# A change to a kernel

A Trainium2 kernel in raw Bass. Each change is traced through the code before it is run; then its result is given, and at the end why.

## The inputs

From the reference program:

~~~python
D_MODEL = 2048
BATCH = 1
SEQ = 512
DEPTH = 1
CHUNK = 64
SSM_WIDTH = D_MODEL // 2
SSM_GROUP = 16
N_SSM_GROUPS = SSM_WIDTH // SSM_GROUP
SSM_STATE = 64
DT_MIN = 1e-3
DT_MAX = 1e-1
HEAD_DIM = 64
N_HEADS = (D_MODEL // 2) // HEAD_DIM
N_KV_HEADS = max(1, N_HEADS // 8)
Q_PER_KV = N_HEADS // N_KV_HEADS
ATTN_WIDTH = N_HEADS * HEAD_DIM
KV_WIDTH = N_KV_HEADS * HEAD_DIM
WINDOW = 128
WINDOW_CHUNKS = WINDOW // CHUNK
KEY_BLOCK = WINDOW_CHUNKS * CHUNK
D_FF = -(-8 * D_MODEL // (3 * 256)) * 256
OFF_U = 0
OFF_Q = OFF_U + SSM_WIDTH
OFF_K = OFF_Q + ATTN_WIDTH
OFF_V = OFF_K + KV_WIDTH
OFF_GA = OFF_V + KV_WIDTH
OFF_GB = OFF_GA + D_MODEL
IN_WIDTH = OFF_GB + D_MODEL
RMS_EPS = 1e-6
NEG_INF = -1e30
kernel_name = 'hybrid_s5_swa_sink_chunk_encoder'
_drawn_inputs = setup_inputs
def setup_inputs(seed: int = 0) -> dict:
    key = jax.random.key(seed)
    ks = jax.random.split(key, 24)
    f32 = jnp.float32
    def nrm(k, shape, scale):
        return jax.random.normal(k, shape, f32) * scale
    nl, g, p, c = DEPTH, N_SSM_GROUPS, SSM_STATE, SSM_GROUP
    n_idx = jnp.arange(p, dtype=f32)
    return {
        'x': nrm(ks[0], (BATCH, SEQ, D_MODEL), 1.0),
        'norm1_g': 1.0 + nrm(ks[1], (nl, D_MODEL), 0.01),
        'w_in': nrm(ks[2], (nl, D_MODEL, IN_WIDTH), D_MODEL ** -0.5),
        'lam_re': -0.5 + nrm(ks[3], (nl, g, p), 0.01),
        'lam_im': math.pi * n_idx + nrm(ks[4], (nl, g, p), 0.01),
        'log_dt': jax.random.uniform(ks[5], (nl, g), f32, math.log(DT_MIN), math.log(DT_MAX)),
        'b_re': nrm(ks[6], (nl, g, p, c), c ** -0.5),
        'b_im': nrm(ks[7], (nl, g, p, c), c ** -0.5),
        'c_re': nrm(ks[8], (nl, g, c, p), p ** -0.5),
        'c_im': nrm(ks[9], (nl, g, c, p), p ** -0.5),
        'd_skip': nrm(ks[10], (nl, g, c), 1.0),
        'w_glu': nrm(ks[11], (nl, SSM_WIDTH, SSM_WIDTH), SSM_WIDTH ** -0.5),
        'b_glu': nrm(ks[12], (nl, SSM_WIDTH), 0.01),
        'sinks': nrm(ks[13], (nl, N_HEADS), 1.0),
        'w_a': nrm(ks[14], (nl, SSM_WIDTH, D_MODEL), SSM_WIDTH ** -0.5),
        'w_b': nrm(ks[15], (nl, ATTN_WIDTH, D_MODEL), ATTN_WIDTH ** -0.5),
        'w_o': nrm(ks[16], (nl, D_MODEL, D_MODEL), D_MODEL ** -0.5),
        'norm2_g': 1.0 + nrm(ks[17], (nl, D_MODEL), 0.01),
        'w_gate': nrm(ks[18], (nl, D_MODEL, D_FF), D_MODEL ** -0.5),
        'w_up': nrm(ks[19], (nl, D_MODEL, D_FF), D_MODEL ** -0.5),
        'w_down': nrm(ks[20], (nl, D_FF, D_MODEL), D_FF ** -0.5),
        'normf_g': 1.0 + nrm(ks[21], (D_MODEL,), 0.01),
    }
def setup_inputs(seed=0):
    import zlib
    import numpy as np
    out = dict(_drawn_inputs(seed))
    spreads = {}
    factors = {'norm1_g': 8.0,
     'lam_re': 64.0,
     'b_re': 2.934,
     'b_im': 2.974,
     'c_re': 2.954,
     'c_im': 2.958,
     'b_glu': 60.434,
     'sinks': 3.484,
     'norm2_g': 31.38,
     'normf_g': 30.548}
    for name, (base, spread) in spreads.items():
        noise = np.random.default_rng([zlib.crc32(name.encode()), seed]).standard_normal(out[name].shape)
        drawn = base * np.exp(spread * noise) if base else spread * noise
        out[name] = __import__('jax').numpy.asarray(drawn.astype(out[name].dtype))
    for name, factor in factors.items():
        out[name] = (out[name] * factor).astype(out[name].dtype)
    return out
~~~

## The kernel

This version passes the check below. Parts that the changes do not touch are left out, as marked.

~~~python
import math
from contextlib import ExitStack
import numpy as np
import concourse.bass as bass
from concourse import mybir
F32 = mybir.dt.float32
F32R = mybir.dt.float32r
ACT = mybir.ActivationFunctionType
ALU = mybir.AluOpType
AX = mybir.AxisListType
P = 128
D = 2048
T = 512
TT = T // P
KT = D // P
HALF = 1024
HT = HALF // P
IN_W = 6400
OFF_Q, OFF_K, OFF_V, OFF_GATE = 1024, 2048, 2176, 2304
DFF = 5632
UNIT = KT * P
NG, GC, NS = 64, 16, 64
L = 8
# ... lines 24 to 31 stand in the diff
DK = [4, 4, 3]
NB = D // 512
EPS = 1e-6
NEG = -1e30
GELU_C = math.sqrt(2.0 / math.pi)
# ... lines 37 to 40 left out
U_GATE = 18
U_GLU = 50
U_AB = 54
U_O = 70
U_FF = 86
FB_UNITS = 2 * FT + NB * len(DK)
U_END = U_FF + FB * FB_UNITS
class Chain:
    def __init__(self, eng, sem):
        self.eng, self.sem, self.base, self.n, self.saved = eng, sem, 0, 0, []
    def __call__(self, ins):
        ins.then_inc(self.sem, 1)
        self.n += 1
        self.eng.wait_ge(self.sem, self.base + self.n)
    def enter(self, j, per):
        self.saved.append(self.base + self.n)
        self.base, self.n = self.saved[-1] + j * per, 0
    def leave(self, times, per):
        assert self.n == per, (self.n, per)
        self.base, self.n = self.saved.pop() + times * per, 0
def build(nc, x, norm1_g, w_in, lam_re, lam_im, log_dt, b_re, b_im, c_re, c_im, d_skip, w_glu, b_glu,
# ... lines 62 to 64 left out
    with ctx:
        base = -(-nc.sbuf_base // 32) * 32
        end = nc.sbuf_usable_end
        def at(name, shape, kb, dt=F32):
            off = base + int(kb * 1024)
            assert off + 4 * int(np.prod(shape[1:])) <= end, name
            return nc.alloc_sbuf_tensor_at(name, shape, dt, offset=off)
        def sem(name):
            return ctx.enter_context(nc.semaphore(name))
        raw = at("raw", [P, 2, UNIT], 0)
        w_hi = at("w_hi", [P, 2, UNIT], 16, F32R)
        w_lo = at("w_lo", [P, 2, UNIT], 32, F32R)
        act_hi = at("act_hi", [P, KT, T], 48, F32R)
        act_lo = at("act_lo", [P, KT, T], 80, F32R)
        ident = at("ident", [P, P], 112)
        vec_t = at("vec_t", [P, 48], 112.5)
# ... lines 81 to 83 left out
        sink_raw = at("sink_raw", [P, 2 * PAIRS], 112.9375)
        row_max = at("row_max", [P, PAIRS], 112.8125)
        neg_max = at("neg_max", [P, PAIRS], 112.84375)
# ... lines 87 to 94 stand in the diff
        q_t = at("q_t", [P, PAIRS, T], A)
        cout = at("cout", [P, 2, GB, L + 1, GC], A + 16)
        tmp = at("tmp", [P, GB * (L + 1) * GC], A + 25)
        bb_pad = at("bb_pad", [P, 2, GB, 2 * GC], A + 29.5)
# ... lines 99 to 105 left out
        state = at("state", [P, M, 2, GP], A + 32)
        b_sb = at("b_sb", [P, 2, GP, GC], A + 48)
        c_sb = at("c_sb", [P, 2, GP, GC], A + 52)
# ... lines 109 to 114 stand in the diff
        dt_r = at("dt_r", [GP, 2], A + 92)
        bin_t = at("bin_t", [P, 2, GB, P], A + 60)
        k_row = at("k_row", [GP, GB, KPAD], A + 68)
        u2 = at("u2", [P, 2 * GB, M], A + 76)
        u_p = at("u_p", [P, 2, L, M], A + 80)
        b_in = at("b_in", [P, 2, GB, L, GC], A + 84)
# ... lines 121 to 124 left out
        cy = at("cy", [P, 2, GB, P], A + 64)
        toe = at("toe", [P, 2 * GB, P], A + 72)
        u2y = at("u2y", [P, 2 * GB, M], A + 80)
        y_sb = at("y_sb", [P, 2, GB, M], A + 84)
        st_c = at("st_c", [P, 2, GB, M], A + 88)
# ... lines 130 to 133 left out
        zz = at("zz", [P, HT, T], A + 64)
        y_in = at("y_in", [P, 2, T], A + 80)
        u_in = at("u_in", [P, 2, T], A + 84)
        g_v = at("g_v", [P, 2, T], A + 88)
# ... lines 138 to 145 left out
        bank = [ctx.enter_context(nc.psum_tensor(f"bank{i}", [P, 512], F32)) for i in range(8)]
# ... lines 147 to 149 left out
        units_done = sem("units_done")
        read_out = sem("read_out")
# ... lines 152 to 162 left out
        vec_ready = sem("vec_ready")
        powers_ready = sem("powers_ready")
        tab_c, tab_b = sem("tab_c"), sem("tab_b")
        bint_done, bint_ready = sem("bint_done"), sem("bint_ready")
        k_done, krow_ready, krow_zero = sem("k_done"), sem("krow_ready"), sem("krow_zero")
        u_stored, u2_here, tab_stored = sem("u_stored"), sem("u2_here"), sem("tab_stored")
# ... lines 169 to 174 left out
        ytab_here, st_staged = sem("ytab_here"), sem("st_staged")
        y_done, y_ev, y_stored = sem("y_done"), sem("y_ev"), sem("y_stored")
        yin_here = [sem("yin_here0"), sem("yin_here1")]
        y_arg, y_tanh, zz_ready = sem("y_arg"), sem("y_tanh"), sem("zz_ready")
        zhi_ready, zlo_ready = sem("zhi_ready"), sem("zlo_ready")
# ... lines 180 to 193 left out
        win_v, glu_v, wa_v, wb_v = k_rows(w_in), k_rows(w_glu), k_rows(w_a), k_rows(w_b)
        wo_v, wg_v, wu_v, wd_v = k_rows(w_o), k_rows(w_gate), k_rows(w_up), k_rows(w_down)
        x_v = x[0].rearrange("(t p) n -> p t n", p=P)
        out_v = out[0].rearrange("(t p) n -> p t n", p=P)
        def slot(tile, p, width):
            return tile[:, p, :].rearrange("p (k n) -> p k n", n=width)
# ... lines 200 to 207 stand in the diff
                sp.dma_start(xt[:, t, :], x_v[:, t, :]).then_inc(x_here[t], 16)
            def load(u, p, src, dst, first=False):
                if not first:
                    sp.wait_ge(lo_ready, u - 1)
                sp.dma_start(dst, src).then_inc(raw_here[p], 16)
            def load_in(b, first=False):
                cols = [b * P, b * P + NBLK * P, b * (2 * P) + OFF_Q, b * (2 * P) + (OFF_Q + P)]
                for i, c in enumerate(cols):
                    load(4 * b + i, i % 2, win_v[:, :, bass.ds(c, P)], slot(raw, i % 2, P), first=first and i < 2)
            load_in(0, True)
            with sp.Fori(1, NBLK) as b:
# ... lines 219 to 228 stand in the diff
                for i in range(2):
                    cols = bass.ds(j * (2 * P) + i * P, P)
                    load(U_AB + 2 * j + i, i, wa_v[:, :, cols], slot(raw, i, P)[:, 0:HT])
                    sp.dma_start(slot(raw, i, P)[:, HT:KT], wb_v[:, :, cols]).then_inc(raw_here[i], 16)
            with sp.Fori(0, NB) as n:
# ... lines 234 to 247 left out
            sp.wait_ge(out_st, 16 * TT)
        @block.gpsimd
        def _(pool):
# ... lines 251 to 262 left out
            for i, w in enumerate((c_re, c_im)):
                for h in range(2):
                    pool.dma_start(par[:, 2 + i].rearrange("g a (c h p) -> g (a c) h p", h=2, p=NS)[:, :, h],
                                   w[0, GP * h:GP * h + GP]).then_inc(par_here, 16)
            pool.wait_ge(par_out, 4)
            pool.memset(k_row[:, :, 0:7 * GC], 0.0).then_inc(krow_zero, 1)
            with pool.Fori(0, NBLK) as b:
                for i in range(2):
                    pool.wait_ge(read_out, 4 * b + (i + 3))
# ... lines 272 to 278 stand in the diff
                                   u_s[b, :, L - 1 - r, :].rearrange("(j c) m -> c j m", c=GC)).then_inc(u2_here, 16)
                pool.wait_ge(tab_c, b + 1)
                apart(pool)
                pool.dma_start(cout_s[b].rearrange("p r g (l c) -> p (r g) (l c)", c=GC),
                               cout[:, :, :, 1:, :].rearrange("p r g l c -> p (r g) (l c)")).then_inc(tab_stored, 16)
                pool.wait_ge(krow_ready, 2 * b + 2)
                apart(pool)
                for h in range(2):
# ... lines 287 to 328 stand in the diff
            for i in range(2):
                for e in range(2):
                    pool.dma_start(gate_in[:, i, e, :], gate_s[16 * e + i]).then_inc(gin_here[i], 16)
            with pool.Fori(1, 8) as j:
# ... lines 333 to 337 left out
            pool.wait_ge(units_done, 2 + U_O)
# ... lines 339 to 342 left out
        def _(act):
            run = nc.scalar.activation
            def hi(q, p, here, n=UNIT):
                act.wait_ge(raw_here[p], here)
                act.wait_ge(units_done, 2 * q + (p + 1))
                run(w_hi[:, p, 0:n], raw[:, p, 0:n], ACT.Copy).then_inc(hi_ready, 1)
            def unit_done(q, p):
                act.wait_ge(units_done, 2 * q + (p + 3))
            def norm(src, dst, g0, c):
# ... lines 352 to 357 left out
                for t in (0, 1):
                    run(dst[:, t, :], src[:, t, :], ACT.Copy, scale=stat[:, 3, t:t + 1]).then_inc(xn_ready, 1)
# ... lines 360 to 363 left out
            def roots(c):
                act.wait_ge(var_ready, c + 1)
                run(stat[:, 2, :], stat[:, 1, :], ACT.Sqrt).then_inc(root_ready, 1)
                act.wait_ge(rstd_ready, c + 1)
            act.wait_ge(dt_here, 48)
            run(dt_r[:, :], dt_r[:, :], ACT.Exp).then_inc(dt_exp, 1)
            act.wait_ge(mag_arg, 1)
            run(lam[:, 2], lam[:, 2], ACT.Exp).then_inc(mag_ready, 1)
            act.wait_ge(ang_ready, 1)
            run(lam[:, 5], lam[:, 4], ACT.Sin, scale=0.5)
            run(lam[:, 6], lam[:, 4], ACT.Sin).then_inc(sin_ready, 1)
            act.wait_ge(vec_ready, 1)
            run(b_half[:, :], vec_t[:, 40:48], ACT.Copy, scale=0.5).then_inc(read_out, 2)
            norm(xt, xt, 0, 0)
            hi(0, 0, arrived(0, 0))
            def mixer_inputs(b, first):
                def step(i):
                    hi(2 * b + (i + 1) // 2, (i + 1) % 2, arrived(2 * b + (i + 1) // 2, 0))
                    unit_done(2 * b + i // 2, i % 2)
                for i in range(2):
# ... lines 384 to 389 stand in the diff
                        bank[2 + e][:, :].rearrange("p (g w) -> p g w", w=P), ACT.Copy).then_inc(bint_ready, 1)
                act.wait_ge(k_done, b + 1)
                if first:
                    act.wait_ge(krow_zero, 1)
                else:
                    act.wait_ge(tab_stored, 48 * b)
# ... lines 396 to 409 stand in the diff
            hi(8, 1, arrived(8, 1))
            unit_done(8, 0)
            act.wait_ge(pads, 1)
            run(k_pad[0:64, 0, CH:], bank[0][0:64, :], ACT.Copy).then_inc(kv_ev, 1)
            run(k_pad[64:P, 1, CH:], bank[0][64:P, :], ACT.Copy).then_inc(read_out, 1)
            act.wait_ge(kv_ev, 1)
            act.wait_ge(read_out, U_KV + 3)
            act.dma_start(k_pad[64:P, 0, CH:], k_pad[0:64, 0, CH:]).then_inc(kv_dup, 16)
            act.dma_start(k_pad[0:64, 1, CH:], k_pad[64:P, 1, CH:]).then_inc(kv_dup, 16)
            act.dma_start(bias[:, :, :], alibi_c[:, :, :]).then_inc(bias_here, 16)
# ... lines 420 to 435 stand in the diff
                act.wait_ge(neg_ready, n + 1)
                for j in range(PAIRS):
                    run(prob[:, j, :], score[:, j, :], ACT.Exp, bias=neg_max[:, j:j + 1], accum_out=den[:, j:j + 1])
                run(sink_e[:, :], sink_e[:, :], ACT.Exp).then_inc(exps, 1)
                gate(1)
                if y is not None:
                    y_part(y, 0)
                gate(2)
                for e in range(2):
                    act.wait_ge(pt_done, 2 * n + (e + 1))
                    run(prob_t[:, 4 * e:4 * e + 4, :], bank[4 + e][:, :].rearrange("p (j w) -> p j w", w=P), ACT.Copy
                        ).then_inc(pt_ready, 1)
                if y is not None:
                    y_part(y, 1)
                    act.wait_ge(y_ev, 2 * y + 2)
                    for t in range(L):
                        act.dma_start(y_s[y, :, t, :].rearrange("(j c) m -> c j m", c=GC),
                                      y_sb[16 * t:16 * t + 16].rearrange("p h g m -> p (h g) m")
                                      ).then_inc(y_stored, 16)
                gate(3)
            def y_part(b, h):
# ... lines 457 to 481 stand in the diff
                    if i > 0:
                        act.wait_ge(yalo_ready, n - 1)
                    run(g_v[:, e, :], bank[2 * e + i % 2][:, :], ACT.Tanh, scale=0.5, bias=b_half[:, n:n + 1]
                        ).then_inc(read_out if e else glu_t, 1)
                for e in range(2):
                    n = 2 * i + e
                    act.wait_ge(glu_m, n + 1)
                    run(ya_hi[:, n, :], g_v[:, e, :], ACT.Copy, scale=0.25).then_inc(yahi_ready, 1)
            def merge(j, last=False):
                q = U_AB // 2 + j
                for i in range(2):
# ... lines 493 to 499 left out
                    run(act_hi[:, 2 * j + i, :], mrg[:, i, :], ACT.Copy, scale=0.5).then_inc(mhi_ready, 1)
# ... lines 501 to 544 left out
        def _(dve):
            v = nc.vector
            own = Chain(dve, dve_own)
            def lo(u, p, n=UNIT):
                dve.wait_ge(hi_ready, u + 1)
                v.tensor_tensor(w_lo[:, p, 0:n], raw[:, p, 0:n], w_hi[:, p, 0:n].bitcast(F32), ALU.subtract
                                ).then_inc(lo_ready, 1)
# ... lines 552 to 571 left out
            for h in range(2):
                ins = v.tensor_scalar(lam[:, 2, h], lam[:, 0, h], dt_r[:, h:h + 1], None, ALU.mult)
# ... lines 574 to 591 left out
            for out_, (i0, i1), (i2, i3), op in ((10, (3, 0), (9, 1), ALU.add), (11, (9, 0), (3, 1), ALU.subtract)):
# ... lines 593 to 595 left out
                ins = v.tensor_tensor(lam[:, out_], lam[:, 7], lam[:, 12], ALU.mult)
# ... lines 597 to 605 left out
            for i in range(4):
                dst = (b_sb if i < 2 else c_sb)[:, i % 2]
                v.tensor_copy(dst.rearrange("p g c -> p c g"), bank[i][:, :].rearrange("p (c g) -> p c g", g=GP)
                              ).then_inc(par_out, 1)
            dve.wait_ge(vec_ready, 1)
# ... lines 611 to 617 left out
            def times(dst, n, xs, ys):
# ... lines 619 to 625 left out
                own(v.tensor_tensor(part(dst, 0), part(dst, 0), t, ALU.subtract))
                own(v.tensor_tensor(t, part(xs, 1), one(0), ALU.mult))
                own(v.tensor_tensor(part(dst, 1), part(xs, 0), one(1), ALU.mult))
                own(v.tensor_tensor(part(dst, 1), part(dst, 1), t, ALU.add))
            times(2, 1, 1, 1)
# ... lines 631 to 639 stand in the diff
            t0 = tmp[:, 0:GP * GC].rearrange("p (g c) -> p g c", c=GC)
            t1 = tmp[:, GP * GC:2 * GP * GC].rearrange("p (g c) -> p g c", c=GC)
# ... lines 642 to 648 left out
            def tables(b, first):
                def blk(tile, r):
                    return tile[:, r, bass.ds(b * GB, GB), :]
                def pw(r, l0, n):
                    return powers[:, l0:l0 + n, r, bass.ds(b * GB, GB)].rearrange("p l g -> p g l")
                def product(out_, a, ar, pr, n, l0):
                    shape = [P, GB, n, GC]
                    return v.tensor_tensor(out_, blk(a, ar).unsqueeze(2).to_broadcast(shape),
# ... lines 657 to 663 stand in the diff
                    rows = slice(64 * h, 64 * h + 64)
                    for r in range(2):
                        v.tensor_copy(bb_pad[rows, r, :, GC * h:GC * h + GC], b_sb[rows, r, bass.ds(b * GB, GB), :])
                ct = tmp[:, :].rearrange("p (g l c) -> p g l c", l=L + 1, c=GC)
                own(product(ct, c_sb, 1, 1, L + 1, 0))
# ... lines 669 to 672 left out
                v.scalar_tensor_tensor(cout[:, 1].rearrange("p g l c -> p (g l c)"),
                                       cout[:, 1].rearrange("p g l c -> p (g l c)"), -1.0, tmp[:, :],
                                       ALU.mult, ALU.subtract).then_inc(tab_c, 1)
# ... lines 676 to 683 left out
                v.tensor_tensor(b_in[:, 1], b_in[:, 1], bt, ALU.add).then_inc(tab_b, 1)
# ... lines 685 to 692 left out
            dve.wait_ge(units_done, 2 + U_KV)
            dve.wait_ge(tab_stored, 16 * 3 * NBLK)
            v.memset(v_t[:, 0:CH], 0.0)
            v.memset(k_pad[:, :, 0:CH], 0.0).then_inc(pads, 1)
            lo(U_KV + 2, 0)
# ... lines 698 to 709 stand in the diff
                                        bank[2 + e][:, :].rearrange("p (j w) -> p j w", w=KEYS),
                                        bias[:, 4 * e:4 * e + 4, :], ALU.add))
                if first:
                    own(v.memset(score[:, :, 0:CH], NEG))
                own(v.tensor_reduce(row_max[:, :], score[:, :, :], AX.X, ALU.max))
# ... lines 715 to 767 stand in the diff
                        dve.wait_ge(glu_t, i + 1)
                    else:
                        dve.wait_ge(read_out, u + 3)
                    v.scalar_tensor_tensor(g_v[:, e, :], g_v[:, e, :], 1.0, zz[:, n, :], ALU.add, ALU.mult
                                           ).then_inc(glu_m, 1)
                for e in range(2):
                    n = 2 * i + e
                    dve.wait_ge(yahi_ready, n + 1)
                    v.scalar_tensor_tensor(ya_lo[:, n, :], g_v[:, e, :], 0.25, ya_hi[:, n, :].bitcast(F32),
                                           ALU.mult, ALU.subtract).then_inc(yalo_ready, 1)
            with dve.Fori(0, 8) as j:
                own.enter(j, 2)
                for i in range(2):
# ... lines 781 to 783 left out
                    dve.wait_ge(units_done, u + 3)
                    own(v.scalar_tensor_tensor(mrg[:, i, :], gate_in[:, i, 0, :], 1.0, bank[i][:, :],
                                               ALU.add, ALU.mult))
                    v.scalar_tensor_tensor(gate_in[:, i, 1, :], gate_in[:, i, 1, :], 1.0, bank[2 + i][:, :],
                                           ALU.add, ALU.mult).then_inc(read_out, 1)
                    dve.wait_ge(read_out, u + 3)
                    v.tensor_tensor(mrg[:, i, :], mrg[:, i, :], gate_in[:, i, 1, :], ALU.add).then_inc(mrg_ready, 1)
# ... lines 791 to 813 left out
            def ff_block(f, last=False):
                u0 = f * FB_UNITS + U_FF
# ... lines 816 to 852 left out
        def _(pe):
# ... lines 854 to 860 left out
            def tile_unit(u, p, out_):
                unit_here(u)
                for k in range(KT):
                    ins = three(out_, slot(w_hi, p, P)[:, k], slot(w_lo, p, P)[:, k], act_hi[:, k], act_lo[:, k],
                                k == 0, k == KT - 1)
                ins.then_inc(units_done, 1)
            def in_unit(u, p):
                pe.wait_ge(read_out, u + 1)
                tile_unit(u, p, bank[p][:, :])
            def norm(src, c):
                pe.wait_ge(xn_ready, TT * (c + 1))
                for k in range(KT):
# ... lines 873 to 876 left out
                    for t in range(TT):
                        ins = nc.tensor.transpose(bank[k % 8][:, t * P:(t + 1) * P], src[:, t, k * P:(k + 1) * P],
                                                  ident[:, :])
                    ins.then_inc(tr_done, 1)
            pe.wait_ge(const_here, 96)
            nc.tensor.transpose(bank[7][:, 0:48], vec_raw[:, :], ident[0:48, 0:48]).then_inc(units_done, 2)
            pe.wait_ge(par_here, 96)
            for i in range(4):
                for c in range(GC):
                    if i < 2:
                        src = par[:, i].rearrange("g h (p c) -> g (h p) c", c=GC)[:, :, c]
                    else:
                        src = par[:, i].rearrange("g a n -> g (a n)")[:, c * P:(c + 1) * P]
                    ins = nc.tensor.transpose(bank[i][:, c * GP:(c + 1) * GP], src, ident[0:GP, 0:GP])
            ins.then_inc(par_t, 1)
            pe.wait_ge(vec_ready, 1)
# ... lines 893 to 895 left out
            for i in range(4):
                ins = nc.tensor.transpose(bank[2][:, i * GP:(i + 1) * GP],
                                          lam[:, 8 + i].rearrange("g h p -> g (h p)"), ident[0:GP, 0:GP])
            ins.then_inc(par_t, 1)
# ... lines 900 to 905 stand in the diff
                        ins = nc.tensor.transpose(bank[2 + e][:, g * P:(g + 1) * P],
                                                  b_in[:, e // 2, 4 * (e % 2) + g].rearrange("p l c -> p (l c)"),
                                                  ident[:, :])
                    ins.then_inc(bint_done, 1)
                for g in range(GB):
                    for r in range(2):
# ... lines 912 to 918 stand in the diff
                    for g in range(GB):
                        for r in range(2):
# ... lines 921 to 927 stand in the diff
                u0 = 4 * n + U_GATE
                in_unit(u0, 0)
                pe.wait_ge(staged, n + 1)
                nc.tensor.transpose(bank[6][:, 0:P], v_ct[:, :], ident[:, :])
                for j in range(PAIRS):
                    for e in range(2):
                        rows = slice(64 * e, 64 * e + 64)
                        ins = mm(bank[2 + j // 4][rows, (j % 4) * KEYS:(j % 4 + 1) * KEYS], q_c[rows, j, :],
                                 k_c[rows, j // 4, :], start=True, stop=True)
                ins.then_inc(scores_done, 1)
                in_unit(u0 + 1, 1)
                if y is not None:
                    y_part(y, 0)
                in_unit(u0 + 2, 0)
                pe.wait_ge(prob_ready, n + 1)
                for j in range(PAIRS):
                    ins = nc.tensor.transpose(bank[4 + j // 4][:, (j % 4) * P:(j % 4 + 1) * P], prob[:, j, :],
                                              ident[:, :])
                    if j % 4 == 3:
                        ins.then_inc(pt_done, 1)
                if y is not None:
                    y_part(y, 1)
                in_unit(u0 + 3, 1)
                pe.wait_ge(pt_ready, 2 * n + 2)
                pe.wait_ge(vc_ready, n + 1)
                for kv in range(2):
                    for e in range(2):
                        ins = mm(bank[6][64 * e:64 * e + 64, 256 * kv:256 * kv + 256], v_c[:, 64 * kv:64 * kv + 64],
                                 prob_t[:, 4 * kv:4 * kv + 4, 64 * e:64 * e + 64], start=True, stop=True)
                ins.then_inc(pv_done, 1)
            def y_part(b, h):
                if h == 0:
                    pe.wait_ge(ytab_here, 16 * 17 * b + 16 * 17)
# ... lines 961 to 964 left out
                for g in range(GB):
                    o = bank[7][:, g * M:(g + 1) * M]
                    mm(o, toe[:, GB * h + g, :], u2y[:, GB * h + g, :], start=True, stop=False)
# ... lines 968 to 977 stand in the diff
                pe.wait_ge(read_out, u + 1)
                for k in range(HT):
                    if i == 0:
                        pe.wait_ge(zlo_ready, k + 1)
                    for e in range(2):
                        cols = slice(e * P, (e + 1) * P)
                        ins = three(bank[2 * e + p][:, :], slot(w_hi, p, 256)[:, k, cols],
                                    slot(w_lo, p, 256)[:, k, cols], act_hi[:, k], act_lo[:, k], k == 0, k == HT - 1)
                ins.then_inc(units_done, 1)
            pe.wait_ge(yblo_ready, 2)
            with pe.Fori(0, 8) as j:
                for i in range(2):
                    u = 2 * j + (U_AB + i)
                    unit_here(u)
                    pe.wait_ge(read_out, u + 1)
                    for e, (a_hi, a_lo) in ((1, (yb_hi, yb_lo)), (0, (ya_hi, ya_lo))):
                        if e == 0:
                            pe.wait_ge(yalo_ready, HT)
                        for k in range(HT):
                            ins = three(bank[2 * e + i][:, :], slot(w_hi, i, P)[:, HT * e + k],
                                        slot(w_lo, i, P)[:, HT * e + k], a_hi[:, k], a_lo[:, k], k == 0, k == HT - 1)
                    ins.then_inc(units_done, 1)
            def tok_unit(u, p, kt0, kn, s_hi, s_lo, first, last, w):
                unit_here(u)
                for t in range(TT):
                    if first:
                        pe.wait_ge(tok_free, w + (t + 1))
                    for k in range(kn):
                        toks = slice(t * P, (t + 1) * P)
                        ins = three(bank[4 + t][:, :], s_hi[:, kt0 + k, toks], s_lo[:, kt0 + k, toks],
# ... lines 1008 to 1019 left out
            with pe.Fori(0, FB) as f:
                u0 = f * FB_UNITS + U_FF
# ... lines 1022 to 1040 left out
    return np.ascontiguousarray(b.transpose(1, 2, 0, 3).reshape(P, PAIRS, KEYS), dtype=np.float32)
# ... lines 1042 to 1049 left out
    for n, shape in (("u_s", (NBLK, 2 * P, L, M)), ("cout_s", (NBLK, P, 2, GB, P)),
                     ("kp_s", (NBLK, GC, 2, GB, KPAD)), ("y_s", (NBLK, 2 * P, L, M)), ("gate_s", (32, P, T))):
# ... lines 1052 to 1056 left out
~~~

## The check

Each version is built for the chip and then run in the instruction-level simulator with its race detector on. The run must end, and the outputs must be finite and agree with the reference within bounds. A version can fail by a data race, a semaphore race, a deadlock, NaN or inf, wrong values, a read of memory that it has not written, or a refusal by the build. The simulator fills memory that was never written with NaN and refuses most reads of bytes that still belong to an earlier tile.

## Change 1, to the kernel above

~~~diff
--- before.py
+++ after.py
@@ -24,8 +24,10 @@
 M = T // L
 GP = NG // 2
 GB = 8
+SCAN = 7
 NBLK = GP // GB
 NCH, CH = 8, 64
+CH_Y, CH_Z = 2, 6
 PAIRS, HD = 8, 64
 KEYS = 128
 FB, FT = 4, 11
@@ -87,8 +89,7 @@
         den = at("den", [P, PAIRS], 112.875)
         sink_e = at("sink_e", [P, PAIRS], 112.90625)
         vec_raw = at("vec_raw", [48, P], 113)
-        ar8 = at("ar8", [P, 2, GP], 113.5)
-        ai8 = at("ai8", [P, 2, GP], 113.75)
+        a8 = at("a8", [P, 2, 2, GP], 113.5)
         A = 114
         xt = at("xt", [P, TT, D], A)
         x1 = at("x1", [P, TT, D], A)
@@ -109,6 +110,7 @@
         powers = at("powers", [P, L + 1, 2, GP], A + 56)
         ab_f = at("ab_f", [P, 4, GP], A + 58.25)
         p_tmp = at("p_tmp", [P, 5, GP], A + 58.75)
+        sc_w = at("sc_w", [P, SCAN + 1, 2, GP], A + 88)
         sc_t = at("sc_t", [P, 2, 2, GP], A + 90)
         par = at("par", [GP, 4, 2, NS * GC], A + 60)
         lam = at("lam", [GP, 16, 2, NS], A + 32)
@@ -200,8 +202,8 @@
         def arrived(q, p):
             return 16 * q + 16
         block = ctx.enter_context(nc.Block())
-        def apart(eng):
-            eng.wait_ge(vec_ready, 1)
+        def apart(eng, n=1):
+            eng.wait_ge(vec_ready if n == 1 else units_done, n)
         @block.sync
         def _(sp):
             for t in range(TT):
@@ -219,10 +221,27 @@
                 load_in(b)
             load(U_KV, 0, win_v[:, :, OFF_K:OFF_K + P], slot(raw, 0, P))
             load(U_KV + 1, 1, win_v[:, :, OFF_V:OFF_V + P], slot(raw, 1, P))
-            with sp.Fori(0, 16) as j:
-                for i in range(2):
-                    load(U_GATE + 2 * j + i, i, win_v[:, :, bass.ds(j * (2 * P) + (OFF_GATE + i * P), P)],
-                         slot(raw, i, P))
+            def load_gates(n, y=None):
+                for i in range(4):
+                    load(4 * n + (U_GATE + i), i % 2, win_v[:, :, bass.ds(n * (4 * P) + (OFF_GATE + i * P), P)],
+                         slot(raw, i % 2, P))
+                    if y is not None and i == 1:
+                        sp.wait_ge(units_done, 4 * n + (2 + U_GATE - 1))
+                        sp.dma_start(cy[:, :, :, :], cout_s[y]).then_inc(ytab_here, 16)
+                        for r in range(L):
+                            sp.dma_start(toe[16 * r:16 * r + 16],
+                                         kp_s[y, :, :, :, 16 * r:16 * r + P].rearrange("c h g w -> c (h g) w")
+                                         ).then_inc(ytab_here, 16)
+                            sp.dma_start(u2y[16 * r:16 * r + 16, :, :],
+                                         u_s[y, :, L - 1 - r, :].rearrange("(j c) m -> c j m", c=GC)
+                                         ).then_inc(ytab_here, 16)
+            with sp.Fori(0, CH_Y) as n:
+                load_gates(n)
+            sp.wait_ge(tab_stored, 16 * 3 * NBLK)
+            with sp.Fori(CH_Y, CH_Z) as n:
+                load_gates(n, y=n - CH_Y)
+            with sp.Fori(CH_Z, NCH) as n:
+                load_gates(n)
             for i in range(4):
                 load(U_GLU + i, i % 2, glu_v[:, :, i * 256:(i + 1) * 256], slot(raw, i % 2, 256))
             with sp.Fori(0, 8) as j:
@@ -272,7 +291,7 @@
                     apart(pool)
                     pool.dma_start(u_s[b, i * P:(i + 1) * P], u_p[:, i]).then_inc(u_stored, 16)
                 pool.wait_ge(u_stored, 32 * b + 32)
-                pool.wait_ge(units_done, 4 * b + 2)
+                pool.wait_ge(units_done, 4 * b + 3)
                 apart(pool)
                 for r in range(L):
                     pool.dma_start(u2[16 * r:16 * r + 16, :, :],
@@ -287,42 +306,32 @@
                     pool.dma_start(kp_s[b, :, h], k_row[16 * h:16 * h + 16]).then_inc(tab_stored, 16)
             pool.wait_ge(state_in, 2 * NBLK)
             pool.wait_ge(powers_ready, 1)
-            with pool.Fori(0, M - 1) as m:
-                own.enter(m, 3)
-                prev, cur = state[:, m], state[:, m + 1]
-                pool.tensor_tensor(sc_t[:, 0], prev, ar8[:, :, :], ALU.mult)
-                own(pool.tensor_tensor(sc_t[:, 1], prev, ai8[:, :, :], ALU.mult))
-                own(pool.tensor_tensor(sc_t[:, 0], sc_t[:, 0], sc_t[:, 1, ::-1, :], ALU.add))
+            def copy(dst, src):
+                return pool.tensor_tensor(dst, src, src, ALU.max)
+            own(copy(sc_w[:, 0], state[:, 0]))
+            with pool.Fori(0, (M - 1) // SCAN) as m:
+                own.enter(m, 3 * SCAN + 3)
                 apart(pool)
-                own(pool.tensor_tensor(cur, cur, sc_t[:, 0], ALU.add))
+                own(copy(sc_w[:, 1:], state[:, bass.ds(m * SCAN + 1, SCAN)]))
+                for i in range(SCAN):
+                    prev, cur = sc_w[:, i], sc_w[:, i + 1]
+                    own(pool.tensor_tensor(sc_t[:, :], prev.unsqueeze(1).to_broadcast([P, 2, 2, GP]), a8[:, :],
+                                           ALU.mult))
+                    own(pool.tensor_tensor(cur, cur, sc_t[:, 0], ALU.add))
+                    own(pool.tensor_tensor(cur, cur, sc_t[:, 1, ::-1, :], ALU.add))
+                own(copy(sc_w[:, 0], sc_w[:, SCAN]))
+                apart(pool, 2)
+                own(copy(state[:, bass.ds(m * SCAN + 1, SCAN)], sc_w[:, 1:]))
+                own.leave((M - 1) // SCAN, 3 * SCAN + 3)
+            own(pool.memset(st_c[:, :, :, 0:1], 0.0))
+            with pool.Fori(0, NBLK) as b:
+                pool.wait_ge(units_done, 4 * b + (2 + U_GATE + 4 * CH_Y))
                 apart(pool)
-                own.leave(M - 1, 3)
-            own(pool.memset(st_c[:, :, :, 0:1], 0.0))
-            pool.wait_ge(tab_stored, 16 * 3 * NBLK)
-            with pool.Fori(0, NBLK) as b:
-                pool.wait_ge(units_done, 4 * b + (2 + U_GATE + 12))
-                apart(pool)
-                pool.dma_start(cy[:, :, :, :], cout_s[b]).then_inc(ytab_here, 16)
-                for r in range(L):
-                    pool.dma_start(toe[16 * r:16 * r + 16],
-                                   kp_s[b, :, :, :, 16 * r:16 * r + P].rearrange("c h g w -> c (h g) w")
-                                   ).then_inc(ytab_here, 16)
-                    pool.dma_start(u2y[16 * r:16 * r + 16, :, :],
-                                   u_s[b, :, L - 1 - r, :].rearrange("(j c) m -> c j m", c=GC)).then_inc(ytab_here, 16)
                 for r in range(2):
                     pool.tensor_copy(st_c[:, r, :, 1:M],
                                      state[:, 0:M - 1, r, bass.ds(b * GB, GB)].rearrange("p m g -> p g m")
                                      ).then_inc(st_staged, 1)
                 pool.wait_ge(y_stored, 128 * b + 128)
-            pool.wait_ge(units_done, 2 + U_GLU)
-            for n in range(HT):
-                if n >= 2:
-                    pool.wait_ge(zz_ready, n - 1)
-                h, b = n // NBLK, n % NBLK
-                pool.dma_start(y_in[:, n % 2, :], y_s[b, h * P:(h + 1) * P].rearrange("c t m -> c (t m)")
-                               ).then_inc(yin_here[n % 2], 16)
-                pool.dma_start(u_in[:, n % 2, :], u_s[b, h * P:(h + 1) * P].rearrange("c t m -> c (t m)")
-                               ).then_inc(yin_here[n % 2], 16)
             pool.wait_ge(zz_ready, HT)
             for i in range(2):
                 pool.wait_ge(gate_st[i], 16 * 16)
@@ -384,6 +393,8 @@
                     step(i)
                     run(u_p[:, i].rearrange("p s m -> p m s"), bank[i][:, :].rearrange("p (m s) -> p m s", s=L),
                         ACT.Copy).then_inc(read_out, 1)
+                step(2)
+                run(q_t[:, 2 * b, :], bank[0][:, :], ACT.Copy).then_inc(read_out, 1)
                 for e in range(4):
                     act.wait_ge(bint_done, 4 * b + (e + 1))
                     run(bin_t[:, e // 2, 4 * (e % 2):4 * (e % 2) + 4, :],
@@ -396,14 +407,12 @@
                 for e in range(2):
                     run(k_row[:, 4 * e:4 * e + 4, 7 * GC:], bank[6 + e][0:GP, :].rearrange("p (g w) -> p g w", w=P),
                         ACT.Copy).then_inc(krow_ready, 1)
-                step(2)
-                run(q_t[:, 2 * b, :], bank[0][:, :], ACT.Copy).then_inc(read_out, 1)
+                step(3)
+                run(q_t[:, 2 * b + 1, :], bank[1][:, :], ACT.Copy).then_inc(read_out, 1)
                 act.wait_ge(x_done, b + 1)
                 for r in range(2):
                     run(state[:, :, r, bass.ds(b * GB, GB)].rearrange("p m g -> p g m"),
                         bank[2 + r][:, :].rearrange("p (g m) -> p g m", m=M), ACT.Copy).then_inc(state_in, 1)
-                step(3)
-                run(q_t[:, 2 * b + 1, :], bank[1][:, :], ACT.Copy).then_inc(read_out, 1)
             mixer_inputs(0, True)
             with act.Fori(1, NBLK) as b:
                 mixer_inputs(b, False)
@@ -420,16 +429,33 @@
             hi(9, 0, arrived(9, 0))
             unit_done(8, 1)
             run(v_t[:, CH:], bank[1][:, :], ACT.Copy).then_inc(read_out, 1)
-            def gates(n, first=False, y=None):
+            def load_y(t):
+                h, b = t // NBLK, t % NBLK
+                if t == 0:
+                    act.wait_ge(y_stored, 16 * L * NBLK)
+                elif t >= 2:
+                    act.wait_ge(zz_ready, t - 1)
+                for dst, src in ((y_in, y_s), (u_in, u_s)):
+                    act.dma_start(dst[:, t % 2, :], src[b, h * P:(h + 1) * P].rearrange("c t m -> c (t m)")
+                                  ).then_inc(yin_here[t % 2], 16)
+            def gates(n, first=False, y=None, z=None):
                 q0 = 2 * n + U_GATE // 2
                 def gate(i):
                     hi(q0 + (i + 1) // 2, (i + 1) % 2, arrived(q0 + (i + 1) // 2, 0))
+                    if z is not None:
+                        if z + i == 0:
+                            load_y(0)
+                        if z + i + 1 < HT:
+                            load_y(z + i + 1)
                     unit_done(q0 + i // 2, i % 2)
                     if not (first and i < 2):
                         act.wait_ge(gate_st[i % 2], 32 * n + 16 * (i // 2))
                     run(gate_o[:, i % 2, :], bank[i % 2][:, :], ACT.Tanh, scale=0.5).then_inc(read_out, 1)
                     act.wait_ge(read_out, 4 * n + (U_GATE + i + 3))
                     act.dma_start(gate_s[4 * n + i], gate_o[:, i % 2, :]).then_inc(gate_st[i % 2], 16)
+                    if z is not None:
+                        act.wait_ge(y_arg, z + i + 1)
+                        run(g_v[:, i % 2, :], g_v[:, i % 2, :], ACT.Tanh, scale=GELU_C).then_inc(y_tanh, 1)
                 gate(0)
                 act.wait_ge(scores_done, n + 1)
                 run(v_c[:, :], bank[6][:, 0:P], ACT.Copy).then_inc(vc_ready, 1)
@@ -457,25 +483,25 @@
                 act.wait_ge(y_done, 2 * b + (h + 1))
                 run(y_sb[:, h], bank[7][:, :].rearrange("p (g m) -> p g m", m=M), ACT.Copy).then_inc(y_ev, 1)
             gates(0, first=True)
-            with act.Fori(1, 4) as n:
+            with act.Fori(1, CH_Y) as n:
                 gates(n)
-            with act.Fori(4, 8) as n:
-                gates(n, y=n - 4)
+            with act.Fori(CH_Y, CH_Z) as n:
+                gates(n, y=n - CH_Y)
+            for n in range(CH_Z, NCH):
+                gates(n, z=4 * (n - CH_Z))
+            for n in range(HT):
+                act.wait_ge(zz_ready, n + 1)
+                run(act_hi[:, n, :], zz[:, n, :], ACT.Copy, scale=0.5).then_inc(zhi_ready, 1)
+            hi(U_GLU // 2, 1, arrived(U_GLU // 2, 1))
             act.wait_ge(yb_ready, NCH)
             for e in range(2):
                 run(yb_hi[:, 4 * e:4 * e + 4, :], q_t[:, 4 * e:4 * e + 4, :], ACT.Copy).then_inc(ybhi_ready, 1)
-            for n in range(HT + 1):
-                if n < HT:
-                    act.wait_ge(y_arg, n + 1)
-                    run(g_v[:, n % 2, :], g_v[:, n % 2, :], ACT.Tanh, scale=GELU_C).then_inc(y_tanh, 1)
-                if n > 0:
-                    act.wait_ge(zz_ready, n)
-                    run(act_hi[:, n - 1, :], zz[:, n - 1, :], ACT.Copy, scale=0.5).then_inc(zhi_ready, 1)
             for i in range(2):
                 act.wait_ge(gate_st[i], 16 * 16)
             for i in range(4):
                 u = U_GLU + i
-                hi((u + 1) // 2, (u + 1) % 2, arrived((u + 1) // 2, 0) + (16 if u + 1 == U_AB else 0))
+                if i > 0:
+                    hi((u + 1) // 2, (u + 1) % 2, arrived((u + 1) // 2, 0) + (16 if u + 1 == U_AB else 0))
                 unit_done(u // 2, u % 2)
                 for e in range(2):
                     n = 2 * i + e
@@ -631,9 +657,9 @@
             times(3, 2, 1, 2)
             times(5, 4, 1, 4)
             for r in range(2):
-                v.tensor_copy(ar8[:, r], powers[:, L, 0, :])
-            v.tensor_scalar(ai8[:, 1], powers[:, L, 1, :], -1.0, None, ALU.mult)
-            v.tensor_copy(ai8[:, 0], powers[:, L, 1, :]).then_inc(powers_ready, 1)
+                v.tensor_copy(a8[:, 0, r], powers[:, L, 0, :])
+            v.tensor_scalar(a8[:, 1, 1], powers[:, L, 1, :], -1.0, None, ALU.mult)
+            v.tensor_copy(a8[:, 1, 0], powers[:, L, 1, :]).then_inc(powers_ready, 1)
             bshape = [P, GP, GC]
             f_re = ab_f[:, 2, :].unsqueeze(2).to_broadcast(bshape)
             f_im = ab_f[:, 3, :].unsqueeze(2).to_broadcast(bshape)
@@ -657,7 +683,7 @@
                                            pw(pr, l0, n).unsqueeze(3).to_broadcast(shape), ALU.mult)
                 lo(4 * b + 1, 1)
                 if not first:
-                    dve.wait_ge(units_done, 4 * b + 2)
+                    dve.wait_ge(k_done, b)
                     dve.wait_ge(tab_stored, 48 * b)
                     apart(dve)
                 for h in range(2):
@@ -698,12 +724,33 @@
             dve.wait_ge(bias_here, 16)
             dve.wait_ge(kv_dup, 32)
             dve.wait_ge(read_out, U_GATE + 2)
-            def attend(n, first=False):
+            def gelu_arg(t):
+                i = t % 2
+                dve.wait_ge(yin_here[i], 32 * (t // 2 + 1))
+                own(v.scalar_tensor_tensor(y_in[:, i, :], u_in[:, i, :], vec_t[:, 32 + t:33 + t], y_in[:, i, :],
+                                           ALU.mult, ALU.add))
+                own(v.tensor_tensor(g_v[:, i, :], y_in[:, i, :], y_in[:, i, :], ALU.mult))
+                own(v.tensor_scalar(g_v[:, i, :], g_v[:, i, :], 0.044715, 1.0, ALU.mult, ALU.add))
+                v.tensor_tensor(g_v[:, i, :], g_v[:, i, :], y_in[:, i, :], ALU.mult).then_inc(y_arg, 1)
+            def gelu(t):
+                i = t % 2
+                dve.wait_ge(y_tanh, t + 1)
+                v.scalar_tensor_tensor(zz[:, t, :].rearrange("p (m t) -> p t m", t=L),
+                                       g_v[:, i, :].rearrange("p (t m) -> p t m", t=L), 1.0,
+                                       y_in[:, i, :].rearrange("p (t m) -> p t m", t=L), ALU.add, ALU.mult
+                                       ).then_inc(zz_ready, 1)
+            def attend(n, first=False, z=None):
                 u0 = 4 * n + U_GATE
+                def lo_gelu(i):
+                    lo(u0 + i + 1, (i + 1) % 2)
+                    if z is not None:
+                        if i > 0:
+                            gelu(z + i - 1)
+                        gelu_arg(z + i)
                 v.tensor_scalar(q_c[:, :, :], q_t[:, :, bass.ds(n * CH, CH)], HD ** -0.5, None, ALU.mult)
                 v.tensor_copy(k_c[:, :, :], k_pad[:, :, bass.ds(n * CH, KEYS)])
                 v.tensor_copy(v_ct[:, :], v_t[:, bass.ds(n * CH, KEYS)]).then_inc(staged, 1)
-                lo(u0 + 1, 1)
+                lo_gelu(0)
                 dve.wait_ge(scores_done, n + 1)
                 for e in range(2):
                     own(v.tensor_tensor(score[:, 4 * e:4 * e + 4, :],
@@ -715,53 +762,42 @@
                 own(v.tensor_tensor(row_max[:, :], row_max[:, :], sink[:, :], ALU.max))
                 own(v.tensor_tensor(sink_e[:, :], sink[:, :], row_max[:, :], ALU.subtract))
                 v.tensor_scalar(neg_max[:, :], row_max[:, :], -1.0, None, ALU.mult).then_inc(neg_ready, 1)
-                lo(u0 + 2, 0)
+                lo_gelu(1)
                 dve.wait_ge(exps, n + 1)
                 own(v.tensor_tensor(den[:, :], den[:, :], sink_e[:, :], ALU.add))
                 own(v.reciprocal(den[:, :], den[:, :]))
                 v.tensor_tensor(prob[:, :, :], prob[:, :, :], den[:, :].unsqueeze(2).to_broadcast([P, PAIRS, KEYS]),
                                 ALU.mult).then_inc(prob_ready, 1)
-                lo(u0 + 3, 1)
-                lo(u0 + 4, 0)
+                lo_gelu(2)
+                lo_gelu(3)
                 dve.wait_ge(pv_done, n + 1)
                 v.tensor_scalar(q_t[:, :, bass.ds(n * CH, CH)], bank[6][:, :].rearrange("p (j w) -> p j w", w=CH),
                                 1.0, None, ALU.mult).then_inc(yb_ready, 1)
+                if z is not None:
+                    gelu(z + 3)
             attend(0, True)
-            with dve.Fori(1, NCH) as n:
+            with dve.Fori(1, CH_Z) as n:
                 own.enter(n - 1, 7)
                 attend(n)
-                own.leave(NCH - 1, 7)
+                own.leave(CH_Z - 1, 7)
+            for n in range(CH_Z, NCH):
+                attend(n, z=4 * (n - CH_Z))
+            for n in range(HT):
+                dve.wait_ge(zhi_ready, n + 1)
+                v.scalar_tensor_tensor(act_lo[:, n, :], zz[:, n, :], 0.5, act_hi[:, n, :].bitcast(F32),
+                                       ALU.mult, ALU.subtract).then_inc(zlo_ready, 1)
+            lo(U_GLU + 1, 1)
             for e in range(2):
                 dve.wait_ge(ybhi_ready, e + 1)
                 part = slice(4 * e, 4 * e + 4)
                 v.tensor_tensor(yb_lo[:, part, :], q_t[:, part, :], yb_hi[:, part, :].bitcast(F32), ALU.subtract
                                 ).then_inc(yblo_ready, 1)
-            for n in range(HT + 2):
-                if n < HT:
-                    i = n % 2
-                    dve.wait_ge(yin_here[i], 32 * (n // 2 + 1))
-                    own(v.scalar_tensor_tensor(y_in[:, i, :], u_in[:, i, :], vec_t[:, 32 + n:33 + n], y_in[:, i, :],
-                                               ALU.mult, ALU.add))
-                    own(v.tensor_tensor(g_v[:, i, :], y_in[:, i, :], y_in[:, i, :], ALU.mult))
-                    own(v.tensor_scalar(g_v[:, i, :], g_v[:, i, :], 0.044715, 1.0, ALU.mult, ALU.add))
-                    v.tensor_tensor(g_v[:, i, :], g_v[:, i, :], y_in[:, i, :], ALU.mult).then_inc(y_arg, 1)
-                if 1 <= n <= HT:
-                    i = (n - 1) % 2
-                    dve.wait_ge(y_tanh, n)
-                    v.scalar_tensor_tensor(zz[:, n - 1, :].rearrange("p (m t) -> p t m", t=L),
-                                           g_v[:, i, :].rearrange("p (t m) -> p t m", t=L), 1.0,
-                                           y_in[:, i, :].rearrange("p (t m) -> p t m", t=L), ALU.add, ALU.mult
-                                           ).then_inc(zz_ready, 1)
-                if n >= 2:
-                    dve.wait_ge(zhi_ready, n - 1)
-                    v.scalar_tensor_tensor(act_lo[:, n - 2, :], zz[:, n - 2, :], 0.5,
-                                           act_hi[:, n - 2, :].bitcast(F32), ALU.mult, ALU.subtract
-                                           ).then_inc(zlo_ready, 1)
             for i in range(2):
                 dve.wait_ge(gate_st[i], 16 * 16)
             for i in range(4):
                 u = U_GLU + i
-                lo(u + 1, (u + 1) % 2)
+                if i > 0:
+                    lo(u + 1, (u + 1) % 2)
                 for e in range(2):
                     n = 2 * i + e
                     if e == 0:
@@ -900,6 +936,7 @@
             with pe.Fori(0, NBLK) as b:
                 for i in range(2):
                     in_unit(4 * b + i, i)
+                in_unit(4 * b + 2, 0)
                 pe.wait_ge(tab_b, b + 1)
                 for e in range(4):
                     for g in range(4):
@@ -912,7 +949,7 @@
                         ins = mm(bank[6 + g // 4][0:GP, (g % 4) * P:(g % 4 + 1) * P], bb_pad[:, r, g, :],
                                  cout[:, r, g, 0:L, :].rearrange("p l c -> p (l c)"), start=r == 0, stop=r == 1)
                 ins.then_inc(k_done, 1)
-                in_unit(4 * b + 2, 0)
+                in_unit(4 * b + 3, 1)
                 pe.wait_ge(bint_ready, 4 * b + 4)
                 pe.wait_ge(u2_here, 128 * b + 128)
                 for h in range(2):
@@ -921,7 +958,6 @@
                             ins = mm(bank[2 + r][64 * h:64 * h + 64, g * M:(g + 1) * M],
                                      bin_t[:, r, g, 64 * h:64 * h + 64], u2[:, GB * h + g, :], start=True, stop=True)
                 ins.then_inc(x_done, 1)
-                in_unit(4 * b + 3, 1)
             in_unit(U_KV, 0)
             in_unit(U_KV + 1, 1)
             def gates(n, y=None):
@@ -968,10 +1004,12 @@
                     mm(o, cy[rows, 0, g, :], st_c[rows, 0, g, :], start=False, stop=False)
                     ins = mm(o, cy[rows, 1, g, :], st_c[rows, 1, g, :], start=False, stop=True)
                 ins.then_inc(y_done, 1)
-            with pe.Fori(0, 4) as n:
+            with pe.Fori(0, CH_Y) as n:
                 gates(n)
-            with pe.Fori(4, 8) as n:
-                gates(n, y=n - 4)
+            with pe.Fori(CH_Y, CH_Z) as n:
+                gates(n, y=n - CH_Y)
+            with pe.Fori(CH_Z, NCH) as n:
+                gates(n)
             for i in range(4):
                 u, p = U_GLU + i, i % 2
                 unit_here(u)
~~~

### Trace

1. Hunks in order.
 - Constants SCAN=7, CH_Y=2, CH_Z=6.
 - `ar8`/`ai8` become `a8` at 113.5; new `sc_w` at A+88.
 - `apart(eng, n)` gains a `units_done` form.
 - SP: `load_gates`, with the `cy`/`toe`/`u2y` loads moved here from Pool.
 - Pool: the u2 wait becomes `4 * b + 3`; the scan is done seven steps at a time through `sc_w`; the table and y_in/u_in loads leave Pool.
 - ACT: `step(2)`/`step(3)` move earlier; `load_y` and the GELU tanh move into the gate chunks; the zhi loop and `hi(U_GLU+1)` move.
 - DVE: `a8`; a `k_done` wait; GELU inside `attend`.
 - PE: units 2 and 3 of a block move ahead of the tables work; y chunks are 2..5.

2. Space and overlap. `a8` is 2·2·32·4 = 512 B, so 113.5 to 114, ending at A. `sc_w` is 8·2·32·4 = 2048 B, A+88 to A+90, meeting `sc_t` at A+90 (512 B). Both lie inside `b_in` (A+84, 8 KiB) and `st_c`/`g_v` (A+88, 4 KiB). Is `b_in` still read when Pool first writes `sc_w`? Pool has waited `state_in, 2 * NBLK`; state is evacuated after `x_done`, which follows `bint_ready`, hence `bint_done`, hence the last transposes of `b_in`. Closed. `st_c` is written after the scan through `own`, so it follows the last `sc_w` read.

3. Scan arithmetic. (64−1)/7 = 9 trips. Trip 0 copies state 1..7, trip 4 states 29..35, trip 8 states 57..63. The `own` calls per trip are 1 + 21 + 1 + 1 = 24 = 3·7+3, so the assertion holds. `a8[:,0,r]` is re, `a8[:,1,1]` is −im, `a8[:,1,0]` is im. With the reversed second half, re gains prev_im·(−im) and im gains prev_re·im. That is the complex product. `max(src, src)` is a copy. The carry `sc_w[:,0] <- sc_w[:,7]` precedes the next trip. All operands are SBUF, which Pool can access.

4. Mixer reorder. PE runs units 0, 1, 2, then the tables work, unit 3, then the state matmuls. `u2` for block b is overwritten after `units_done >= 4b+3`. A unit u is complete at value u+3 (base 2 from the vector transpose), so this means unit 4b is done. PE issues it after block b−1's `x_done` matmuls, and the Trainium skill (TensorE) says matmuls complete in program order. Closed. DVE's `k_done, b` covers PE's last reads of `bb_pad` and `cout`, and also the earlier `b_in` transposes. ACT evacuates unit 2 before `bint`, in PE's order; banks 0 and 1 carry the units while 2, 3, 6, 7 carry the tables, so no cycle appears in the printed lines.

5. SP table loads. The old Pool loop ended each trip with `pool.wait_ge(y_stored, 128 * b + 128)`, so trip b+1 overwrote `cy`, `toe`, `u2y` only after both halves of y block b had been evacuated and stored. SP has no `y_stored` wait. What protects the single-buffered tables? The line is `sp.wait_ge(units_done, 4 * n + (2 + U_GATE - 1))`. Take n = 3 (y = 1): 12 + 19 = 31, which is unit 28 done. Chunk 2 has u0 = 4·2+18 = 26, so unit 28 is u0+2 of chunk 2, not its last unit 29.

6. Where does PE read the tables in chunk 2? The order is `in_unit(u0 + 2, 0)`, `pe.wait_ge(prob_ready, n + 1)`, eight transposes, `y_part(y, 1)`, then `in_unit(u0 + 3, 1)`. So `y_part(0, 1)`, which reads `toe[:, GB * h + g, :]`, `u2y[:, GB * h + g, :]` and `cy[rows, ...]`, follows unit 28 and precedes unit 29. The wait at 31 is met before those reads start.

7. Does SP's preceding `load` supply the order? For i = 1, u = 31 and it waits `lo_ready >= 30`, which means lo(29) is done. DVE runs lo(29) in `lo_gelu(2)` directly after `prob_ready`, needing hi(29). ACT does that hi at the head of `gate(2)` with `units_done >= 30`, which is unit 27 done. ACT's `y_part(y, 1)` comes after `gate(2)`. Neither engine has seen `y_done` for h = 1. SP's earlier waits concern lower `lo_ready` values or `tab_stored`. Nothing leads from `y_part(0,1)` to this point.

8. So SP's DMA into `cy`, `toe`, `u2y` for y = 1 and PE's matmul reads for y = 0, h = 1 touch the same bytes with no order. The `cy` and `toe` writes cover both halves of the tables. The same holds at n = 4 (value 35, unit 32, while y_part(1,1) comes before unit 33) and at n = 5. For n = 2 no earlier table is read and the wait is harmless. Timing makes the overlap likely as well: SP may pass once unit 28 ends, while PE still has the transposes and 8 groups of matmuls to run.

9. Remaining overlays. `zz`, `y_in`, `u_in`, `g_v` cover the tables, `y_sb` and `st_c`. `load_y(0)` waits `y_stored, 16 * L * NBLK` = 512, all y stores, and DVE's first `g_v` write follows `yin_here`. Closed.

10. GELU interleave. In `gate(1)` of chunk 6, `hi` precedes `load_y(2)`, which waits `zz_ready >= 1`. DVE runs `gelu(0)` after lo(u0+2), which needs only that hi and `y_tanh` 1 from `gate(0)`. In chunk 7, `load_y(5)` waits `zz_ready >= 4`, incremented by `gelu(z + 3)` after `pv_done`, which needs units and `pt_ready` already handled. No deadlock. `act_hi` is rewritten after ACT's `unit_done` of the last gate unit. Closed.

11. Pool's `st_c` staging keeps its `y_stored` wait, and PE's `ytab_here` target of 272·(b+1) counts 17 DMAs per block, matching 1 + 2·8.

12. Ranking. The only fault found is step 8: a write-after-read hazard on the y tables, one unit short of covering the second half. It is unordered on every schedule from n = 3 on, so a race detector should report it before stale or mixed table values could matter. The forecast is a data race between SP's table DMA and PE's `y_part(…, 1)`.

Verdict before the run: it fails with a data race (chance of passing: 6 in 100).

### Result

The version was refused by the build.

~~~text
AssertionError: tensor_tensor on nc.gpsimd: max with in0 dt.float32, in1 dt.float32 and out dt.float32 has no Pool-engine datapath: with a floating-point out the Pool engine runs only pow, or add, subtract and mult on floating-point inputs (neuron-cc: NCC_IBIR766 "the Pool engine only supports pow/add/subtract/mult for float TensorTensor", or NCC_IXCG966 / NCC_IXCG083 when in0 is a 32- or 64-bit integer); use nc.vector.tensor_tensor
  line 1092, in kernel: build(nc, *args)
  line 268, in build: @block.gpsimd
  line 311, in _: own(copy(sc_w[:, 0], state[:, 0]))
  line 310, in copy: return pool.tensor_tensor(dst, src, src, ALU.max)
~~~

## Trying a fix

The build refuses `tensor_tensor` on `nc.gpsimd`: for a floating-point output the Pool engine runs only pow, add, subtract and mult, and here both inputs and the output are float32 with max. The change set this off with `return pool.tensor_tensor(dst, src, src, ALU.max)`; its first call, `own(copy(sc_w[:, 0], state[:, 0]))`, stops the build, and the three loop calls share the helper. Step 3 tested the value of max, not whether Pool has it. A repair needs an exact copy on Pool; `pool.tensor_copy`, already used for `st_c`, supplies it and leaves the 24 chained increments. Step 8's race stands behind this refusal: SP must await `4 * n + (2 + U_GATE)`, which is the previous chunk's last unit, issued after `y_part(..., 1)`.

~~~diff
--- before.py
+++ after.py
@@ -227,5 +227,5 @@
                          slot(raw, i % 2, P))
                     if y is not None and i == 1:
-                        sp.wait_ge(units_done, 4 * n + (2 + U_GATE - 1))
+                        sp.wait_ge(units_done, 4 * n + (2 + U_GATE))
                         sp.dma_start(cy[:, :, :, :], cout_s[y]).then_inc(ytab_here, 16)
                         for r in range(L):
@@ -308,5 +308,5 @@
             pool.wait_ge(powers_ready, 1)
             def copy(dst, src):
-                return pool.tensor_tensor(dst, src, src, ALU.max)
+                return pool.tensor_copy(dst, src)
             own(copy(sc_w[:, 0], state[:, 0]))
             with pool.Fori(0, (M - 1) // SCAN) as m:
~~~

The copy becomes a form that Pool already runs in this kernel, with the same operands and one increment per call. At n = 3 the wait becomes 32, so unit 29 is done, and with it the earlier table reads. No cycle follows: units 30 and 31 are loaded before the wait, and unit 29 needs neither. The risk lies in left-out overlays and waits, since the split of `yb_hi` and the GELU moved past `zz_ready`. A pass is more likely than not. Chance of passing: 77 in 100.

The patched version passed the check.

The run confirms that the build accepts `pool.tensor_copy` and that the patched version passes the check; it was not run on a chip. The copy's patch cures the fault. The new wait, proposed with it, was not tested alone. The patch's forecast has the GELU moved past `zz_ready`; the GELU moved earlier, into chunks 6 and 7, and only the split of `yb_hi` moved behind ACT's loop of waits on `zz_ready`.

## Why change 1 failed

The rule that decides is the builder's, given in the message: on Pool, a float `tensor_tensor` is limited by its operation, whatever its values, semaphores or timing. Before the change, the scan's `tensor_tensor` calls were only `ALU.mult` and `ALU.add`, inside that limit. The new scan's multiplies and adds stay inside it too.

On a chip. The build refuses this version, so no program exists and nothing reaches a chip.

The trace in hindsight. Step 3 went wrong. It closed the copy with "`max(src, src)` is a copy" and "All operands are SBUF, which Pool can access". The arithmetic and the memory were checked; that Pool accepts max on float32 was assumed. The printed code did give reason to test it: the old scan used Pool `tensor_tensor` only with `ALU.mult` and `ALU.add`, so in the printed code `ALU.max` was a new engine and operation pair, on float32 tiles.

The race in steps 5 to 8 was never run, because the build stopped first and the patched version already has the later wait. Its counts hold: at n = 3 the wait is for 31, which is unit 28, and PE issues `y_part(y, 1)` after that unit. In the patched version the wait is for 32, unit 29, which PE issues after those reads. Step 12's forecast of a data race was wrong: the race was not the version's only fault, and the build refused the version before it could run.

Three smaller slips did not change the forecast. Step 1 says that units 2 and 3 move ahead of the tables work, but unit 3 stays after it and moves only ahead of the state matmuls, as step 4 says. Step 4 leaves out banks 4 and 5, which the `b_in` transposes also write through `bank[2 + e]` with e from 0 to 3; banks 0 and 1 still carry only the units there. Step 7 leaves out, among SP's earlier waits, the one on `units_done` at n = 2; it is for 27, which is unit 24, and so does not order the table reads of chunk 2 either.

To carry over. When a change introduces an ALU operation on Pool that the kernel did not use there before, check that operation against the dtypes of its inputs and its output, apart from the memory and the arithmetic. For a float32 `tensor_tensor` on Pool, the message allows only pow, add, subtract and mult.
